# A change to a kernel

A Trainium2 kernel in Tile. Each change is traced through the code before it is run; then its result is given, and at the end why.

## The inputs

From the reference program:

~~~python
D_MODEL = 1024
BATCH = 1
SEQ = 512
DEPTH = 2
N_MIXERS = 2
N_SSD_LAYERS = (DEPTH + 1) // 2
N_HGRN_LAYERS = DEPTH // 2
SSD_EXPAND = 2
SSD_D_INNER = SSD_EXPAND * D_MODEL
SSD_HEAD_DIM = 64
SSD_N_HEADS = SSD_D_INNER // SSD_HEAD_DIM
SSD_N_GROUPS = 4
SSD_HEADS_PER_GROUP = SSD_N_HEADS // SSD_N_GROUPS
SSD_D_STATE = 128
SSD_CONV_WIDTH = 4
SSD_CHUNK = 128
SSD_BC_DIM = SSD_N_GROUPS * SSD_D_STATE
SSD_CONV_DIM = SSD_D_INNER + 2 * SSD_BC_DIM
SSD_IN_DIM = SSD_D_INNER + SSD_CONV_DIM + SSD_N_HEADS
HGRN_EXPAND = 128
HGRN_N_HEADS = D_MODEL // HGRN_EXPAND
HGRN_HEAD_V = D_MODEL // HGRN_N_HEADS
HGRN_CHUNK = 64
HGRN_IN_DIM = 4 * D_MODEL
D_FF = 4 * D_MODEL
PLE_DIM = 256
DEEPNORM_ALPHA = (2.0 * DEPTH) ** 0.25
DEEPNORM_BETA = (8.0 * DEPTH) ** -0.25
LN_EPS = 1e-5
RMS_EPS = 1e-5
kernel_name = "hybrid_ssd_hgrn2_deepnorm_trunk"
~~~

The reference program's inputs, by name, type and shape:

~~~text
x: float32 [1, 512, 1024]
p: float32 [2, 1, 512, 256]
ssd_w_in: float32 [1, 1024, 5152]
ssd_conv_w: float32 [1, 4, 3072]
ssd_conv_b: float32 [1, 3072]
ssd_dt_bias: float32 [1, 32]
ssd_a_log: float32 [1, 32]
ssd_d: float32 [1, 32]
ssd_norm_w: float32 [1, 2048]
ssd_w_out: float32 [1, 2048, 1024]
hgrn_w_in: float32 [1, 1024, 4096]
hgrn_lower_bounds: float32 [1, 1024]
hgrn_norm_w: float32 [1, 128]
hgrn_w_out: float32 [1, 1024, 1024]
ln_g: float32 [2, 2, 1024]
ln_b: float32 [2, 2, 1024]
mlp_w1: float32 [2, 1024, 4096]
mlp_w2: float32 [2, 4096, 1024]
ple_w_proj: float32 [2, 256, 1024]
ple_w_gate: float32 [2, 1024, 1024]
~~~

## The kernel

This version passes the check below. Parts that the changes do not touch are left out, as marked.

~~~python
from contextlib import ExitStack
import numpy as np
import concourse.bass as bass
from concourse import mybir
from concourse._compat import with_exitstack
F32 = mybir.dt.float32
F32R = mybir.dt.float32r
U8 = mybir.dt.uint8
AF = mybir.ActivationFunctionType
ALU = mybir.AluOpType
PSUM = bass.MemoryType.PSUM
P = 128
T = 512
NCH = 4
D = 1024
DI = 2048
NG = 4
FF = 4096
PLE = 256
ALPHA = 4.0 ** 0.25
EPS = 1e-5
LEAD = 100
RAWS = 3
FIRST = 1000
SOON = 40
TURN = 200
PERIODS = ("TTTTTTTT",) + 3 * ("TTQTQTQTQTQTQTQ",) + ("QQQQQQQ",)
SUMS = (150, 300, 300, 300)
JOBS = "q0 q1 v0 q2 q3 g0 q4 q5 v1 q6 q7 g1 o".split()
LEADIN = 6.0
GAPS = (6.0, 12.0, 9.0, 9.0), (11.0, 10.0, 10.0, 10.0), (12.0, 11.0, 11.0, 11.0), (10.0, 9.0, 5.0, 4.0), (4.0, 4.0, 5.0, 0.0)
CONSTS = dict(ident=P, triu=P, eps=1, convw=96, convb=24, dskip=16, snw=16, dtc=2, hlb=8, hnw=1)
@with_exitstack
def trunk(ctx: ExitStack, tc, a):
    nc = tc.nc
    pool = lambda name, bufs, **kw: ctx.enter_context(tc.tile_pool(name=name, bufs=bufs, **kw))
    cpool = pool("consts", 1)
    raws = pool("raws", RAWS)
    whip = pool("whip", 6)
    wlop = pool("wlop", 6)
    b8 = pool("b8", 9)
    accp = pool("accp", 1)
    w4 = pool("w4", 2)
    sm = pool("sm", 2)
    pad = pool("pad", 1)
    psj = pool("psj", 4, space=PSUM)
    pst = pool("pst", 1, space=PSUM)
    psy = pool("psy", 1, space=PSUM)
    psm = pool("psm", 1, space=PSUM)
    uid = [0]
    def nm(s):
        uid[0] += 1
        return f"{s}_{uid[0]}"
    def mk(p, shape, tag, dt=F32, **kw):
        return p.tile(list(shape), dt, tag=tag, name=nm(tag), **kw)
    def f32(t):
        return t.bitcast(F32)
    two = dict(cv=2, cm=2, cbm=2, pv=2)
    mlp = dict(r=8, blk=2, sg=2)
    bufs = dict(ssd=dict(two, xs=3, sz=3, btok=2, xdt=2, xw=2, ecs=2, ss=2), mlp0=mlp, hgrn=dict(qx=2, f=2, k=4, qo=2, qt=4, xc=2, gg=2, tot=4, sc=2, scd=2, btok=2), mlp1=mlp)
    phase = []
    def begin(name):
        if phase:
            phase[1].__exit__(None, None, None)
            phase.clear()
        phase.append(tc.tile_pool(name=name, bufs=1, reuse_waits="tile"))
        phase.append(phase[0].__enter__())
        phase.reverse()
        phase.append(bufs[name])
    def tmp(tag, shape, dt=F32):
        return mk(phase[0], shape, tag, dt, bufs=phase[2].get(tag, 1))
    def bank(p, tag):
        return mk(p, [P, T], tag)
    def bc(ap, axis, n):
        v = ap.unsqueeze(axis)
        shape = list(v.shape)
        shape[axis] = n
        return v.to_broadcast(shape)
    def unit(src, lead=LEAD):
        n = src.shape[1]
        with tc.high_priority(offset=lead):
            raw = mk(raws, [P, 1024], "raw")
            nc.sync.dma_start(raw[:, :n], src)
        return split(raw[:, :n], lead)
    def split(f, lead=LEAD):
        n = f.shape[1]
        with tc.high_priority(offset=lead):
            hi = mk(whip, [P, 1024], "whi", F32R)
            nc.scalar.copy(hi[:, :n], f)
            lo = mk(wlop, [P, 1024], "wlo", F32R)
            nc.vector.tensor_sub(lo[:, :n], f, f32(hi[:, :n]))
        return hi, lo
    def mm3(out, sh, sl, mh, ml, start, stop, **kw):
        nc.tensor.matmul(out, sh, mh, start=start, stop=False, **kw)
        nc.tensor.matmul(out, sh, ml, start=False, stop=False, **kw)
        nc.tensor.matmul(out, sl, mh, start=False, stop=stop, **kw)
    class Split:
        def __init__(self, n):
            self.hi = [mk(b8, [P, 4, T], "b8", F32R) for _ in range((n + 3) // 4)]
            self.lo = [mk(b8, [P, 4, T], "b8", F32R) for _ in range((n + 3) // 4)]
        def h(self, k, sl=slice(0, T)):
            return self.hi[k // 4][:, k % 4, sl]
        def l(self, k, sl=slice(0, T)):
            return self.lo[k // 4][:, k % 4, sl]
    def project(src, xs, ps, m=P, tok=slice(0, T)):
        hi, lo = src
        for k in range(8):
            c = slice(k * m, (k + 1) * m)
            mm3(ps[:m, tok], hi[:, c], lo[:, c], xs.h(k, tok), xs.l(k, tok), k == 0, k == 7)
    nc.gpsimd.memset(mk(pad, [P, 16], "pad"), 0.0)
    begin("ssd")
    acc = mk(accp, [P, NCH, D], "acc")
    zero = tmp("y", [P, P])
    with tc.high_priority(offset=FIRST + 100):
        nc.vector.memset(zero, 0.0)
        rest = bank(psm, "pm")
        for i in range(8):
            nc.tensor.matmul(rest[:, 0:P], zero, zero, start=True, stop=True)
    x_s = Split(8)
    early = [(mk(whip, [P, 4, 256], "whi", F32R), mk(wlop, [P, 4, 256], "wlo", F32R)) for _ in range(2)]
    with tc.high_priority(offset=FIRST):
        slots = [acc[:, k, 0:768] for k in range(4)]
        slots += [mk(w4, [P, 2, T], "ab"[k % 2]).rearrange("p a t -> p (a t)")[:, 0:768] for k in range(4)]
        for k in range(8):
            nc.sync.dma_start(slots[k], a["xw"][k])
            if k == 3:
                dtw = mk(raws, [P, 1024], "raw")
# ... lines 128 to 141 left out
    for name, n in CONSTS.items():
        cols[name] = cst[:, at : at + n]
        at += n
    ident, triu, eps = cols["ident"], cols["triu"], cols["eps"]
    convw = cols["convw"].rearrange("p (i k) -> p i k", k=4)
    convb, dskip, snw, hlb, hnw = (cols[n] for n in ("convb", "dskip", "snw", "hlb", "hnw"))
    dtc = cols["dtc"]
    ones_l = tmp("cm", [P, P])
    nc.gpsimd.memset(ones_l, 1.0)
    ones_s = mk(cpool, [P, 64], "ones_s")
    nc.gpsimd.memset(ones_s, 1.0 / 512)
    def ln_params(i):
        g = mk(w4, [P, D], "a")
        b = mk(w4, [P, D], "b")
        nc.sync.dma_start(g, a["ln"][2 * i : 2 * i + 1, :].to_broadcast([P, D]))
        nc.sync.dma_start(b, a["ln"][2 * i + 1 : 2 * i + 2, :].to_broadcast([P, D]))
        return g, b
    def layer_norm(c, gb, sums, junk):
        src = acc[:, c, :]
        mv = mk(sm, [P, 2], "lnmv")
        sd = mk(sm, [P, 1], "lnsd")
        if sums is None:
            st = mk(sm, [P, 2, 6], "lnst")
            for h in range(2):
                nc.vector.bn_stats(st[:, h, :], src[:, h * 512 : (h + 1) * 512])
            nc.vector.bn_aggr(mv, st.rearrange("p a b -> p (a b)"))
            nc.scalar.activation(sd, mv[:, 1:2], AF.Sqrt, bias=eps)
        else:
            nc.vector.tensor_scalar(mv[:, 0:1], sums[:, c, 0:1], sums[:, c, 1:2], -1.0 / D, ALU.add, ALU.mult)
            sq = mk(sm, [P, 2], "lnsq")
            for h in range(2):
                nc.scalar.activation(
# ... lines 174 to 176 left out
            nc.scalar.activation(sd, mv[:, 1:2], AF.Sqrt, scale=1.0 / D, bias=eps)
        rs = mk(sm, [P, 1], "lnrs")
        nc.vector.reciprocal(rs, sd)
        shift = ALU.subtract if sums is None else ALU.add
        nc.vector.scalar_tensor_tensor(src, src, mv[:, 0:1], gb[0], shift, ALU.mult)
        nc.vector.scalar_tensor_tensor(src, src, rs, gb[1], ALU.mult, ALU.add)
    def transpose_split(src, dst, c):
        sl = slice(c * P, (c + 1) * P)
        pts = bank(pst, "pt"), bank(psm, "pm")
        for q, pt in enumerate(pts):
            for j in range(4):
                k = 4 * q + j
                nc.tensor.transpose(pt[:, j * P : (j + 1) * P], src[:, k * P : (k + 1) * P], ident)
        for q, pt in enumerate(pts):
            v = pt.rearrange("p (j t) -> p j t", j=4)
            h = dst.hi[q][:, :, sl]
            with tc.high_priority(offset=TURN):
                nc.scalar.copy(h, v)
                nc.vector.tensor_sub(dst.lo[q][:, :, sl], v, f32(h))
    def out_part(units, n, xs, c, h, first, scale, last=False, sums=None):
        sl = slice(c * P, (c + 1) * P)
        ps = bank(psj, "pj")
        for k in range(n):
            hi, lo = units[k // 2]
            ks = slice((k % 2) * 512, (k % 2 + 1) * 512)
            mm3(ps, xs.h(k, sl), xs.l(k, sl), hi[:, ks], lo[:, ks], k == 0, k == n - 1)
        d = acc[:, c, h * 512 : (h + 1) * 512]
        with tc.high_priority(offset=SOON if last else 0):
            if scale is not None:
                nc.vector.scalar_tensor_tensor(d, ps, scale[:, c : c + 1], d, ALU.mult, ALU.add)
            elif sums is not None:
                nc.vector.tensor_tensor_reduce(d, ps, d, 1.0, 0.0, ALU.add, ALU.add, sums[:, c, h : h + 1])
            elif first:
                nc.vector.scalar_tensor_tensor(d, d, ALPHA, ps, ALU.mult, ALU.add)
            else:
                nc.vector.tensor_add(d, ps, d)
    def out_project(w, xs, first, after=None, turned=None, sums=None, scale=None):
        if after is not None:
            units = [unit(w[i]) for i in range(4)]
            for c in range(NCH):
                for h in range(2):
                    out_part(units[2 * h : 2 * h + 2], 4, xs, c, h, first, scale, True, sums)
                after(c)
                turned(c)
        else:
            for h in range(2):
                units = [unit(w[2 * h + i]) for i in range(2)]
                for c in range(NCH):
                    out_part(units, 4, xs, c, h, first, scale)
    def norm(i, junk=lambda: tmp("sg", [P, T])):
        gb = ln_params(i)
        h_s = Split(8)
        sums = mk(sm, [P, NCH, 2], "lnsum") if i else None
        def chunk(c):
            with tc.high_priority(offset=SOON if c < 2 or i % 2 == 0 else 0):
                layer_norm(c, gb, sums, junk)
        return h_s, chunk, lambda c: transpose_split(acc[:, c, :], h_s, c), sums
# ... lines 234 to 236 left out
        def put(name, f):
            hi, lo = blk[name][:, 0, ks, :], blk[name][:, 1, ks, :]
            nc.scalar.copy(hi, f)
            nc.vector.tensor_sub(lo, f, f32(hi))
# ... lines 241 to 251 left out
    def weight_sums(w, lead):
        t = [[None, None] for _ in range(4)]
        def load(i, u, src):
            t[i][u] = tmp("r", [P, 1024])
            nc.sync.dma_start(t[i][u], src)
# ... lines 257 to 267 left out
        return t
    def block_product(w, blk, lead, first, after=None, turns=None, sums=None):
        t1, t2, t3, t4 = weight_sums(w, lead)
        seen = set() if first else {(i, j) for i in range(2) for j in range(2)}
        banks = {}
        def product(x, f, name, start, i, j, turns=None):
            us = [split(v) if f in (t1, t2, t3, t4) else unit(v) for v in f]
            if start:
# ... lines 276 to 297 left out
            seen.add((i, j))
        p1 = lambda: product("a11", w[0][0], "x", True, 0, 0)
        p2 = lambda: product("a12", w[1][0], "z", True, 0, 0)
        p6 = lambda: product("s2", t2, "x", False, 1, 0)
        p7 = lambda: product("s3", t3, "y", True, 1, 1)
        p5 = lambda: product("s1", t1, "x", False, 1, 1)
        p4 = lambda: product("a22", t4, "y", False, 1, 0)
        p3 = lambda: product("s4", w[1][1], "x", False, 0, 1, turns)
        for f in (p1, p7, p6, p4, p5, p2, p3) if after else (p1, p2, p6, p7, p5, p4, p3):
            f()
            if after and f is p5:
                after(0), after(1)
            if after and f is p3:
                after(2), after(3)
            yield
    def mlp_and_gate(layer, h_s, last):
        w1, w2 = a[f"w1_{layer}"], a[f"w2_{layer}"]
        blocks = {}
        def hidden(g):
# ... lines 317 to 321 left out
            for p in range(2):
                tiles = [4 * (2 * g + r) + 2 * p + i for r in range(2) for i in range(2)]
                us = []
                if g == p == 0:
                    for m in tiles:
                        us.append((unit(w1[m]), bank(psj, "pj")))
                        project(us[-1][0], h_s, us[-1][1], tok=slice(0, 256))
                zs = []
                for r in range(2):
                    z = mk(w4, [P, 2, T], "ab"[r])
                    for i in range(2):
# ... lines 333 to 335 left out
                        else:
                            ps = bank(psj, "pj")
                            project(unit(w1[tiles[2 * r + i]]), h_s, ps)
                        nc.scalar.activation(z[:, i], ps, AF.Relu)
                        if i == 1:
                            nc.scalar.activation(z, z, AF.Square)
                            zs.append(z)
                            if r == 1:
                                half_blocks(blocks[g], *zs, p)
                        yield
        for g, period in enumerate(PERIODS):
            if g < 4:
                tiles = hidden(g)
            if g > 0:
# ... lines 350 to 357 left out
                w = [[[w2[8 * g - 8 + 4 * i + 2 * j + u] for u in range(2)] for j in range(2)] for i in range(2)]
                products = block_product(w, blocks.pop(g - 1), SUMS[g - 1], g == 1, *((after, lambda: turned(0), sums) if g == 4 else ()))
            for op in period:
                next(tiles if op == "T" else products)
        x_n = None if last else Split(8)
        late = []
        def turn(h, c):
            sl = slice(c * P, (c + 1) * P)
            pt = bank(pst, "pt")
            for j in range(4):
                nc.tensor.transpose(pt[:, j * P : (j + 1) * P], acc[:, c, h * 512 + j * P : h * 512 + (j + 1) * P], ident)
            v = pt.rearrange("p (j t) -> p j t", j=4)
            hh = x_n.hi[h][:, :, sl]
            nc.scalar.copy(hh, v)
            nc.vector.tensor_sub(x_n.lo[h][:, :, sl], v, f32(hh))
        pps = {}
        def proj(c, pu):
            pp = pps[c] = bank(*((psj, "pj") if c > 1 and pps else (psy, "py%d" % (c % 2))))
            for k in range(2):
                ks = slice(k * 512, (k + 1) * 512)
                mm3(pp, p_s[0][:, k, c * P : (c + 1) * P], p_s[1][:, k, c * P : (c + 1) * P], pu[0][:, ks], pu[1][:, ks], k == 0, k == 1)
        for h in range(2):
            pu = unit(a[f"wp_{layer}"][h])
            gu = [unit(a[f"wg_{layer}"][4 * h + j]) for j in range(4)]
            for c in range(NCH):
# ... lines 383 to 388 left out
                if h == 1:
                    proj(c, pu)
                pp = pps.pop(c)
                pg = bank(psj, "pj")
                sg = tmp("sg", [P, T])
                parts = 2 if last and h == 1 and c == NCH - 1 else 1
                for i in range(parts):
                    n = 512 // parts
                    if i:
                        pg = bank(psj, "pj")
                    cs = slice(i * n, (i + 1) * n)
                    for k in range(8):
                        ks = slice((k % 2) * 512 + i * n, (k % 2) * 512 + (i + 1) * n)
                        mh, ml = gu[k // 2][0][:, ks], gu[k // 2][1][:, ks]
                        mm3(pg[:, cs], h_s.h(k, sl), h_s.l(k, sl), mh, ml, k == 0, k == 7)
                        if h == 0 and c < 2 and k == 2:
                            turned(c + 2)
                    nc.scalar.activation(sg[:, cs], pg[:, cs], AF.Sigmoid)
# ... lines 407 to 409 left out
                    nc.vector.tensor_add(d, sg[:, cs], d)
                    if last:
                        nc.sync.dma_start(a["out"][c * P : (c + 1) * P, fs], d)
                while late:
                    late.pop(0)()
                if not last:
                    late.append(lambda h=h, c=c: turn(h, c))
        return x_n, late
    ps = bank(psj, "pj")
    first = [bank(psy, "py0"), bank(psy, "py1")]
    for k in range(8):
        if k == 6:
            for i in range(8):
                for c in range(NCH):
                    nc.tensor.matmul(
                        ps[32 * c : 32 * c + 32, 0:P],
                        dtw[:, 32 * i : 32 * i + 32],
                        slots[i][:, c * P : (c + 1) * P],
                        start=i == 0,
                        stop=i == 7,
                        skip_group_check=True,
                    )
        parts = [tuple(v[:, k % 4, i * P : (i + 1) * P] for v in early[k // 4]) for i in range(2)]
        if k == 0:
            for out, (hi, lo) in zip(first, parts):
                nc.tensor.matmul(out, hi, x_s.h(0), start=True, stop=False)
            for out, (hi, lo) in zip(first, parts):
                nc.tensor.matmul(out, lo, x_s.h(0), start=False, stop=False)
            for out, (hi, lo) in zip(first, parts):
                nc.tensor.matmul(out, hi, x_s.l(0), start=False, stop=False)
        else:
            for out, (hi, lo) in zip(first, parts):
                mm3(out, hi, lo, x_s.h(k), x_s.l(k), False, k == 7)
    row = lambda tag: tmp(tag, [P, P])
    dtb, alog = dtc[:, 0:1], dtc[:, 1:2]
    pre = ps[:, 0:P]
    ab = row("xs")
    nc.scalar.activation(ab, pre, AF.Abs, bias=dtb)
    nc.scalar.activation(ab, ab, AF.Exp, scale=-1.0)
    vb = row("sz")
    nc.vector.tensor_scalar(vb, pre, dtb, 0.0, ALU.add, ALU.max)
    up = row("cv")
    nc.vector.tensor_scalar_add(up, ab, 1.0)
    r1 = row("cbm")
    nc.vector.scalar_tensor_tensor(r1, up, -1.0, ab, ALU.add, ALU.subtract)
    ru = row("cbm")
    nc.vector.reciprocal(ru, up)
    nc.vector.tensor_mul(r1, r1, ru)
    nc.scalar.activation(up, up, AF.Ln)
    nc.vector.tensor_sub(up, up, r1)
    dt = row("xdt")
    nc.vector.tensor_add(dt, vb, up)
    ea = mk(cpool, [P, 1], "ea")
    nc.scalar.activation(ea, alog, AF.Exp)
    da = row("xs")
    nc.vector.tensor_scalar(da, dt, ea, -1.0, ALU.mult, ALU.mult)
    cs = row("y")
    nc.vector.tensor_tensor_scan(cs, ones_l, da, 0.0, ALU.mult, ALU.add)
    csd = a["csd"]
    for c in range(NCH):
        nc.sync.dma_start(csd[:, c * P : (c + 1) * P], cs[32 * c : 32 * c + 32, :])
    wt = row("sz")
    nc.scalar.activation(wt, cs, AF.Exp, scale=-1.0, bias=cs[:, P - 1 : P])
    nc.vector.tensor_mul(wt, wt, dt)
    def dt_tail():
        pt = bank(psm, "pm")
        for i, src in enumerate((dt, wt, cs)):
            nc.tensor.transpose(pt[:, i * P : (i + 1) * P], src, ident)
        t = mk(cpool, [P, 3, NCH, 32], "toks")
        nc.vector.tensor_copy(t, pt[:, : 3 * P].rearrange("p (i c h) -> p i c h", i=3, c=NCH))
        return [t[:, i] for i in range(3)]
    def conv_silu(ps, i, out):
        cv = tmp("cv", [P, T])
        nc.scalar.activation(cv, ps, AF.Identity, scale=convw[:, i, 3:4], bias=convb[:, i : i + 1])
        for k in range(3):
            d = 3 - k
            nc.vector.scalar_tensor_tensor(cv[:, d:], ps[:, : T - d], convw[:, i, k : k + 1], cv[:, d:], ALU.mult, ALU.add)
        nc.scalar.activation(out, cv, AF.Silu)
    wssd = a["wssd"]
    def projected(i):
        if i < 2:
            return first[i]
        ps = bank(psj, "pj")
        project(unit(wssd[i - 2]), x_s, ps)
        return ps
    def bc_group(g):
        bcm = []
        for which in range(2):
            ps = projected(10 * g + which)
            t = tmp(("bm", "cm")[which], [P, T])
            conv_silu(ps, 16 + 4 * which + g, t)
            bcm.append(t)
        return bcm
    def bc_prep(bcm, pt, spare):
        bm, cm = bcm
        for c in range(3):
            nc.tensor.transpose(pt[:, c * P : (c + 1) * P], bm[:, c * P : (c + 1) * P], ident)
        btok = tmp("btok", [P, 3, P])
        nc.scalar.copy(btok, pt[:, : 3 * P].rearrange("p (c n) -> p c n", c=3))
        pc = bank(psy, spare)
        for c in range(NCH):
            sl = slice(c * P, (c + 1) * P)
            nc.tensor.matmul(pc[:, sl], bm[:, sl], cm[:, sl], start=True, stop=True)
        cbm = tmp("cbm", [P, T])
        nc.vector.tensor_mul(
            cbm.rearrange("p (c l) -> p c l", c=NCH), pc.rearrange("p (c l) -> p c l", c=NCH), bc(triu, 1, NCH)
        )
        return btok, cbm, cm
    toks = []
    prep, live, decay = {}, {}, {}
    def x_part(j):
        ps = projected(10 * (j // 4) + 2 + 2 * (j % 4))
        xs = tmp("xs", [P, T])
        conv_silu(ps, j, xs)
        live[j] = [xs]
    def z_part(j):
        ps = projected(10 * (j // 4) + 3 + 2 * (j % 4))
        sz = tmp("sz", [P, T])
        nc.scalar.activation(sz, ps, AF.Silu)
        live[j].append(sz)
    def load_decay(j):
        csb = mk(w4, [P, 2, T], "a")
        nc.sync.dma_start(csb, bass.AP(tensor=csd.tensor, offset=csd.offset + 2 * j * T, ap=[[0, P], [T, 2], [1, T]]))
        decay[j] = csb
    def turn_x(j, pt):
        dt_tok, w_tok, cs_tok = toks
        xs = live[j][0]
        for c in range(NCH):
            nc.tensor.transpose(pt[:, c * P : (c + 1) * P], xs[:, c * P : (c + 1) * P], ident)
        hs = slice(2 * j, 2 * j + 2)
        ptv = pt.rearrange("p (c h q) -> p c h q", c=NCH, h=2)
        xw = tmp("xw", [P, 3, 2, 64])
        nc.vector.tensor_mul(xw, ptv[:, 0:3], bc(w_tok[:, 0:3, hs], 3, 64))
        xdt = tmp("xdt", [P, NCH, 2, 64])
        nc.vector.tensor_mul(xdt, ptv, bc(dt_tok[:, :, hs], 3, 64))
        live[j] += [xw, xdt]
    def decays(j):
        dt_tok, w_tok, cs_tok = toks
        csb = decay.pop(j)
        btok, cbm, cm = prep[j // 4]
        cd = mk(sm, [P, 2, NCH], "cd")
        nc.scalar.activation(cd, csb.rearrange("p h (c l) -> p h c l", c=NCH)[:, :, :, P - 1], AF.Exp)
        m = mk(w4, [P, 2, T], "b")
        for r in range(2):
            for c in range(NCH):
                sl = slice(c * P, (c + 1) * P)
                nc.vector.tensor_scalar(
                    m[:, r, sl], csb[:, r, sl], cs_tok[:, c, 2 * j + r : 2 * j + r + 1], 0.0, ALU.subtract, ALU.min
                )
        ecs = tmp("ecs", [P, 2, 3 * P])
        nc.scalar.activation(ecs, csb[:, :, P:], AF.Exp)
        nc.scalar.activation(m, m, AF.Exp)
        nc.vector.tensor_mul(m, m, bc(cbm, 1, 2))
        nc.vector.tensor_mul(ecs, ecs, bc(cm[:, P:], 1, 2))
        live[j] += [cd, m, ecs]
    def states(j):
        xs, sz, xw, xdt, cd, m, ecs = live[j]
        btok = prep[j // 4][0]
        pst_ = bank(psm, "pm")
        for c in range(3):
            nc.tensor.matmul(
                pst_[:, c * P : (c + 1) * P], btok[:, c, :], xw[:, c].rearrange("p h q -> p (h q)"), start=True, stop=True
            )
        pv = tmp("pv", [P, 3, 2, 64])
        stv = pst_[:, : 3 * P].rearrange("p (c h q) -> p c h q", c=3, h=2)
        with tc.high_priority(offset=LEAD + SOON):
            nc.vector.tensor_copy(pv[:, 0], stv[:, 0])
            for c in range(1, 3):
                nc.vector.tensor_mul(pv[:, c], pv[:, c - 1], bc(cd[:, :, c], 2, 64))
                nc.vector.tensor_add(pv[:, c], stv[:, c], pv[:, c])
        live[j].append(pv)
    def mixed(j):
        xs, sz, xw, xdt, cd, m, ecs, pv = live.pop(j)
        yd = bank(psy, "py%d" % (j % 2))
        for c in range(NCH):
            sl = slice(c * P, (c + 1) * P)
            for r in range(2):
                nc.tensor.matmul(yd[64 * r : 64 * r + 64, sl], xdt[:, c, r, :], m[:, r, sl], start=True, stop=c == 0)
            for r in range(2 if c else 0):
                nc.tensor.matmul(
                    yd[64 * r : 64 * r + 64, sl],
                    pv[:, c - 1, r, :],
                    ecs[:, r, (c - 1) * P : c * P],
                    start=False,
                    stop=True,
                )
        return yd, xs, sz
    ys, ss = {}, {}
    def finish(j, yd, xs, sz):
        g, i = j // 4, j % 4
        if i == 0:
            ys[g] = Split(4)
        y = tmp("y", [P, T])
        nc.vector.scalar_tensor_tensor(y, xs, dskip[:, j : j + 1], yd, ALU.mult, ALU.add)
        nc.vector.tensor_mul(y, y, sz)
        w = snw[:, j : j + 1]
        nc.scalar.activation(ys[g].h(i), y, AF.Copy, scale=w)
        nc.vector.scalar_tensor_tensor(ys[g].l(i), y, w, f32(ys[g].h(i)), ALU.mult, ALU.subtract)
        sq = tmp("ss" if i == 0 else "sq", [P, T])
        nc.scalar.activation(sq, y, AF.Square)
        if i == 0:
            ss[g] = sq
        else:
            nc.vector.tensor_add(ss[g], ss[g], sq)
    def rms_group(g, pr):
        for c in range(NCH):
            for r in range(0, P, 64):
                nc.tensor.matmul(
                    pr[r : r + 64, 64 * c : 64 * c + 64], ss[g][:, c * P + r : c * P + r + 64], ones_s, start=True, stop=True
                )
        ri = mk(sm, [P, NCH], "ri")
        nc.scalar.activation(ri, pr[:, : 64 * NCH].rearrange("p (c n) -> p c n", c=NCH)[:, :, 0], AF.Sqrt, bias=eps)
        nc.vector.reciprocal(ri, ri)
        return ri
    def pieces(g, ri):
        for h in range(2):
            units = [unit(a["wso"][4 * g + 2 * h + i]) for i in range(2)]
            for c in range(NCH):
                out_part(units, 4, ys[g], c, h, False, ri)
                yield
    outs = iter(())
    bcm = {}
    with tc.manual_schedule(engines={mybir.EngineType.PE}):
        for j in range(17):
            if j < 16:
                load_decay(j)
                if j % 4 == 0:
                    bcm[j // 4] = bc_group(j // 4)
                x_part(j)
            if j == 0:
                z_part(0)
                continue
            if j == 4:
                nc.sync.dma_start(acc, a["x"])
                for c in range(NCH):
                    nc.vector.tensor_scalar(acc[:, c, :], acc[:, c, :], ALPHA, None, ALU.mult)
            if j == 1:
                z_part(1)
                prep[0] = bc_prep(bcm[0], bank(pst, "pt"), "py0")
                toks.extend(dt_tail())
                turn_x(0, bank(psy, "py1"))
                decays(0)
                continue
            if j == 2:
                turn_x(1, bank(pst, "pt"))
                decays(1)
                states(0)
                z_part(2)
                states(1)
                finish(0, *mixed(0))
                turn_x(2, bank(pst, "pt"))
                decays(2)
                continue
            if j == 16:
                next(outs), next(outs)
            states(j - 1)
            done = mixed(j - 2)
            if j % 4 == 2 and j > 2:
                outs = pieces(j // 4 - 1, rms_group(j // 4 - 1, bank(psy, "py1")))
            finish(j - 2, *done)
            if j < 16:
                z_part(j)
                if j % 4 == 0:
                    prep[j // 4] = bc_prep(bcm[j // 4], bank(psm, "pm"), "py1")
                turn_x(j, bank(pst, "pt"))
                decays(j)
                next(outs, None), next(outs, None)
        next(outs)
        finish(15, *mixed(15))
        next(outs)
        for _ in outs:
            pass
    h_s, *after = norm(0)
    out_project(a["wso"][12:16], ys[3], False, *after, scale=rms_group(3, bank(psm, "pm")))
    begin("mlp0")
    x_s, late = mlp_and_gate(0, h_s, False)
    begin("hgrn")
    maskf = tmp("mf", [P, 32])
    nc.sync.dma_start(maskf, a["masks"][:, 0:32])
    masks = tmp("mu", [P, 112], U8)
    raw_masks = tmp("tot", [P, 256])
    nc.sync.dma_start(raw_masks[:, 0:112], a["masks"][:, 32:])
    nc.vector.tensor_copy(masks, raw_masks[:, 0:112])
    full = [tmp("sc", [P, NCH, P]) for _ in range(2)]
    for t in full:
        nc.gpsimd.memset(t, 0.0)
    lb0 = mk(cpool, [P, 8], "lb0")
    nc.vector.tensor_sub(lb0, hlb, hlb)
    nc.scalar.activation(lb0, lb0, AF.Exp)
    lbr = mk(cpool, [P, 8], "lbr")
    nc.vector.reciprocal(lbr, lb0)
    nc.vector.tensor_mul(lb0, lb0, lbr)
    lb = mk(cpool, [P, 8], "lb")
    nc.vector.tensor_sub(lb, lb0, lb0)
    lbc = mk(cpool, [P, 8], "lbc")
    nc.vector.tensor_scalar(lbc, lb, -1.0, 1.0, ALU.mult, ALU.add)
    def gated(i, which, by_chunk=False):
        name = "vg"[which]
        pair = [mk(w4, [P, NCH, 256], "ab"[which]) for _ in range(2 - i)]
        if i:
            if which == 0:
                made["last"] = mk(b8, [P, 2, NCH, 256], "b8")
            pair.append(made["last"][:, which])
        ps = {}
        def part(c, j, un):
            if j == 0:
                ps[c] = bank(psj, "pj")
            sl = slice(c * P, (c + 1) * P)
            for k in range(2):
                hi, lo = (v[:, k * 512 : (k + 1) * 512] for v in un)
                mm3(ps[c], x_s.h(2 * j + k, sl), x_s.l(2 * j + k, sl), hi, lo, j == k == 0, j == 3 and k == 1)
                yield 0.68
            if j == 3:
                for t, half in zip(pair, (0, 256)):
                    nc.scalar.activation(t[:, c, :], ps[c][:, half : half + 256], AF.Silu if which else AF.Copy)
        source = lambda j: unit(a["whvg"][8 * i + 4 * which + j])
# ... lines 726 to 730 left out
        else:
            for j in range(4):
                un = source(j)
                for c in range(NCH):
                    yield from part(c, j, un)
        made[name, 2 * i], made[name, 2 * i + 1] = pair
    def qf(h):
        ps = []
        for w in range(2):
            hi, lo = unit(a["whq"][2 * h + w])
            ps.append(bank(psj, "pj"))
            for k in range(8):
                c = slice(k * P, (k + 1) * P)
                mm3(ps[w], hi[:, c], lo[:, c], x_s.h(k), x_s.l(k), k == 0, k == 7)
                yield 0.68
            if w == 0:
                q = tmp("qx", [P, 32, 40])
                nc.scalar.copy(
                    q[:, :, 0:16].rearrange("p n (r j) -> p n r j", r=4), ps[0].rearrange("p (n j r) -> p n r j", n=32, r=4)
# ... lines 750 to 754 left out
        nc.scalar.activation(kk, ps[1], AF.Sigmoid, scale=-1.0)
        nc.scalar.activation(kk, kk, AF.Copy, scale=lbc[:, h : h + 1])
        made["q", h] = q, f, kk
    def out0():
        for h in range(2):
            units = [unit(a["who"][2 * h + i]) for i in range(2)]
            for c in range(NCH):
                sl = slice(c * P, (c + 1) * P)
                ps = bank(psj, "pj")
                for k in range(4):
                    hi, lo = units[k // 2]
# ... lines 766 to 770 left out
    def background():
        values = gated(0, 0, True)
        for _ in range(8):
            yield next(values)
        for f in late:
            f()
        for job in JOBS:
            i = int(job[1:] or 0)
            if job == "v0":
                yield from values
                continue
            yield from out0() if job == "o" else qf(i) if job[0] == "q" else gated(i, "vg".index(job[0]))
    made = {}
    bg = background()
    credit = [0.0]
    def need(*key):
        while key not in made:
            next(bg)
        return made[key]
    def fill(n):
        credit[0] += n
        while credit[0] > 0:
            n = next(bg, None)
            if n is None:
                return
            credit[0] -= n
    vec = nc.vector
    R = range(2)
    def scores(n):
        q, f, kk = zip(*(need("q", 2 * n + r) for r in R))
        own = lambda: [bank(psy, "py%d" % r) for r in R]
        groups = lambda t: t.rearrange("p (n j r) -> p n r j", n=32, r=4)
        rj = lambda t, r: t.rearrange("p n (r j) -> p n r j", r=r)
        fg = [groups(t) for t in f]
        small = [tmp("scd", [P, NCH, 32]) for r in R]
        for r in R:
            vec.tensor_mul(rj(q[r][:, :, 16:28], 3), rj(q[r][:, :, 4:16], 3), fg[r][:, :, 1:4, :])
# ... lines 808 to 810 left out
        def blocks(ps, base, n, moving):
            for r in R:
                for c in range(NCH):
                    for b in range(4):
                        ts = slice(128 * c + 32 * b, 128 * c + 32 * b + 32)
                        nc.tensor.matmul(
                            ps[r][32 * b : 32 * b + 32, base + n * c : base + n * c + n],
                            kk[r][:, ts],
                            moving(r, 4 * c + b),
                            start=True,
                            stop=True,
                        )
        def choose(view, at, psv):
            n = view.shape[3]
            m = masks[:, at : at + 8 * n].rearrange("p (g a b) -> p g a b", g=2, a=n)
            vec.copy_predicated(view, bc(m, 1, NCH), psv)
        pc = own()
        blocks(pc, 0, 80, lambda r, b: q[r][:, 2 * b : 2 * b + 2, :].rearrange("p n x -> p (n x)"))
        q4 = [tmp("qo", [P, 32, 28]) for r in R]
        tots = [tmp("tot", [P, 256]) for r in R]
        t4 = [t[:, 0:128] for t in tots]
        fr = [t.rearrange("p (n r) -> p n r", r=4) for t in f]
        for r in R:
            out = q4[r][:, :, 0:16].rearrange("p n (j r) -> p n r j", r=4)
            f0 = fg[r][:, :, 0, :]
            for i, (at, step) in enumerate(((0, 16), (28, 8))):
                for e in range(2):
                    vec.tensor_mul(out[:, :, 2 * i + e, :], q[r][:, :, at + step * e : at + step * e + 4], f0)
# ... lines 839 to 859 left out
        pc = own()
        blocks(pc, 0, 56, lambda r, b: q4[r][:, 2 * b : 2 * b + 2, :].rearrange("p n x -> p (n x)"))
        qt = [tmp("qt", [P, T]) for r in R]
# ... lines 863 to 888 left out
        xc = [tmp("xc", [P, NCH, 3, 32]) for r in R]
# ... lines 890 to 904 left out
        pc = [t.rearrange("p (c l) -> p c l", c=NCH) for t in own()]
# ... lines 906 to 918 left out
        tot = []
# ... lines 920 to 940 left out
        kk, qt, tot, small = made["tail", n]
        s = halves[n // 2]
        spare = lambda: [bank(pst, "pt"), bank(psm, "pm")]
        pt = spare()
# ... lines 945 to 993 left out
        pt = spare()
# ... lines 995 to 1019 left out
        for _ in bg:
# ... lines 1021 to 1041 left out
def _tiles_m(w):
    k, m = w.shape
    return np.ascontiguousarray(w.reshape(k // P, P, m // P, P).transpose(2, 1, 0, 3)).reshape(m // P, P, k)
def _tiles_g(w):
    k = w.shape[0]
    v = w.reshape(k // 512, 2, 2, P, 2, 512).transpose(0, 4, 1, 3, 2, 5)
    return np.ascontiguousarray(v).reshape(k // 128, P, D)
def _tiles_h(w):
    k = w.shape[0]
    v = w.reshape(k // 256, 2, P, 2, 512).transpose(3, 0, 2, 1, 4)
    return np.ascontiguousarray(v).reshape(k // 128, P, D)
def _cols(v):
    return np.ascontiguousarray(v.reshape(-1, P).T)
def _rows(v):
    return np.ascontiguousarray(v.reshape(-1, P, v.shape[1]).transpose(1, 0, 2))
def kernel(**inputs):
# ... lines 1058 to 1076 left out
    dtc = np.tile(np.stack([g["ssd_dt_bias"][0], g["ssd_a_log"][0]], axis=1), (4, 1))
# ... lines 1078 to 1111 left out
    for name, v in arrays.items():
        v = np.ascontiguousarray(v)
        feeds[f"in_{name}"] = v
        args[name] = nc.dram_tensor(f"in_{name}", v.shape, mybir.dt.from_np(v.dtype), kind="ExternalInput").ap()
    args["csd"] = nc.dram_tensor("csd", (32, T), F32).ap()
    args["out"] = nc.dram_tensor("out_0", (T, D), F32, kind="ExternalOutput").ap()
# ... lines 1118 to 1122 left out
~~~

## The check

Each version is built for the chip and then run in the instruction-level simulator with its race detector on. The run must end, and the outputs must be finite and agree with the reference within bounds. A version can fail by a data race, a semaphore race, a deadlock, NaN or inf, wrong values, a read of memory that it has not written, or a refusal by the build. The simulator fills memory that was never written with NaN and refuses most reads of bytes that still belong to an earlier tile. Tile gives a tile its slot at its first write; tiles of one tag take their slots in the order in which the code first writes them, while other ready work may be reordered; a deadlock over slots is found when the kernel is built. The race detector takes semaphore waits and drains, with what follows from them, as order. Queue order serves between TensorE's matmuls and transposes, except in the row-tile case below; on another engine it does not order a compute instruction's write after an earlier compute instruction's read, whatever the distance. It also counts as data races, when nothing orders them, two engines on one PSUM bank and 32-partition quadrant, reads included; two matmuls from different row tiles of one tiling mode into one bank and quadrant; and two Pool instructions in which different Q7 cores both read or both write the same 16 partitions, the cores being counted from each operand's start partition. A wait on an engine's compute instruction covers its earlier compute instructions. Most reads of SBUF or PSUM bytes last written under another tensor's name are refused, padding included.

## Change 1, to the kernel above

~~~diff
--- before.py
+++ after.py
@@ -55,9 +55,9 @@
         return p.tile(list(shape), dt, tag=tag, name=nm(tag), **kw)
     def f32(t):
         return t.bitcast(F32)
-    two = dict(cv=2, cm=2, cbm=2, pv=2)
+    two = dict(cv=2, cm=2)
     mlp = dict(r=8, blk=2, sg=2)
-    bufs = dict(ssd=dict(two, xs=3, sz=3, btok=2, xdt=2, xw=2, ecs=2, ss=2), mlp0=mlp, hgrn=dict(qx=2, f=2, k=4, qo=2, qt=4, xc=2, gg=2, tot=4, sc=2, scd=2, btok=2), mlp1=mlp)
+    bufs = dict(ssd=dict(two, xs=4, sz=4, xdt=2, ecs=2, ss=2), mlp0=mlp, hgrn=dict(qx=2, f=2, k=4, qo=2, qt=4, xc=2, gg=2, tot=4, sc=2, scd=2, btok=2), mlp1=mlp)
     phase = []
     def begin(name):
         if phase:
@@ -452,7 +452,7 @@
     nc.vector.tensor_scalar_add(up, ab, 1.0)
     r1 = row("cbm")
     nc.vector.scalar_tensor_tensor(r1, up, -1.0, ab, ALU.add, ALU.subtract)
-    ru = row("cbm")
+    ru = row("btok")
     nc.vector.reciprocal(ru, up)
     nc.vector.tensor_mul(r1, r1, ru)
     nc.scalar.activation(up, up, AF.Ln)
@@ -500,13 +500,12 @@
             conv_silu(ps, 16 + 4 * which + g, t)
             bcm.append(t)
         return bcm
-    def bc_prep(bcm, pt, spare):
+    def bc_prep(bcm, pt, pc):
         bm, cm = bcm
         for c in range(3):
             nc.tensor.transpose(pt[:, c * P : (c + 1) * P], bm[:, c * P : (c + 1) * P], ident)
         btok = tmp("btok", [P, 3, P])
         nc.scalar.copy(btok, pt[:, : 3 * P].rearrange("p (c n) -> p c n", c=3))
-        pc = bank(psy, spare)
         for c in range(NCH):
             sl = slice(c * P, (c + 1) * P)
             nc.tensor.matmul(pc[:, sl], bm[:, sl], cm[:, sl], start=True, stop=True)
@@ -516,7 +515,7 @@
         )
         return btok, cbm, cm
     toks = []
-    prep, live, decay = {}, {}, {}
+    prep, live, decay, pair = {}, {}, {}, {}
     def x_part(j):
         ps = projected(10 * (j // 4) + 2 + 2 * (j % 4))
         xs = tmp("xs", [P, T])
@@ -526,28 +525,35 @@
         ps = projected(10 * (j // 4) + 3 + 2 * (j % 4))
         sz = tmp("sz", [P, T])
         nc.scalar.activation(sz, ps, AF.Silu)
-        live[j].append(sz)
+        if j in live:
+            live[j].insert(1, sz)
+        return sz
     def load_decay(j):
         csb = mk(w4, [P, 2, T], "a")
         nc.sync.dma_start(csb, bass.AP(tensor=csd.tensor, offset=csd.offset + 2 * j * T, ap=[[0, P], [T, 2], [1, T]]))
         decay[j] = csb
-    def turn_x(j, pt):
+    def turn_pair(k, pts):
         dt_tok, w_tok, cs_tok = toks
-        xs = live[j][0]
-        for c in range(NCH):
-            nc.tensor.transpose(pt[:, c * P : (c + 1) * P], xs[:, c * P : (c + 1) * P], ident)
-        hs = slice(2 * j, 2 * j + 2)
-        ptv = pt.rearrange("p (c h q) -> p c h q", c=NCH, h=2)
-        xw = tmp("xw", [P, 3, 2, 64])
-        nc.vector.tensor_mul(xw, ptv[:, 0:3], bc(w_tok[:, 0:3, hs], 3, 64))
-        xdt = tmp("xdt", [P, NCH, 2, 64])
-        nc.vector.tensor_mul(xdt, ptv, bc(dt_tok[:, :, hs], 3, 64))
-        live[j] += [xw, xdt]
+        xw = tmp("xw", [P, 3, 2, 2, 64])
+        pair[k] = [xw, mk(sm, [P, 2, 2, NCH], "cd")]
+        for t, pt in enumerate(pts):
+            xs = live[2 * k + t][0]
+            for c in range(NCH):
+                nc.tensor.transpose(pt[:, c * P : (c + 1) * P], xs[:, c * P : (c + 1) * P], ident)
+        views = [pt.rearrange("p (c h q) -> p c h q", c=NCH, h=2) for pt in pts]
+        for t, v in enumerate(views):
+            j = 2 * k + t
+            nc.vector.tensor_mul(xw[:, :, t], v[:, 0:3], bc(w_tok[:, 0:3, 2 * j : 2 * j + 2], 3, 64))
+        for t, v in enumerate(views):
+            j = 2 * k + t
+            xdt = tmp("xdt", [P, NCH, 2, 64])
+            nc.vector.tensor_mul(xdt, v, bc(dt_tok[:, :, 2 * j : 2 * j + 2], 3, 64))
+            live[j].append(xdt)
     def decays(j):
         dt_tok, w_tok, cs_tok = toks
         csb = decay.pop(j)
         btok, cbm, cm = prep[j // 4]
-        cd = mk(sm, [P, 2, NCH], "cd")
+        cd = pair[j // 2][1][:, j % 2]
         nc.scalar.activation(cd, csb.rearrange("p h (c l) -> p h c l", c=NCH)[:, :, :, P - 1], AF.Exp)
         m = mk(w4, [P, 2, T], "b")
         for r in range(2):
@@ -561,25 +567,25 @@
         nc.scalar.activation(m, m, AF.Exp)
         nc.vector.tensor_mul(m, m, bc(cbm, 1, 2))
         nc.vector.tensor_mul(ecs, ecs, bc(cm[:, P:], 1, 2))
-        live[j] += [cd, m, ecs]
-    def states(j):
-        xs, sz, xw, xdt, cd, m, ecs = live[j]
-        btok = prep[j // 4][0]
-        pst_ = bank(psm, "pm")
+        live[j] += [m, ecs]
+    def states(k):
+        xw, cd = pair[k]
+        btok = prep[k // 2][0]
+        ps = bank(pst, "pt"), bank(psm, "pm")
+        st = [ps[c // 2][:, c % 2 * 256 : c % 2 * 256 + 256] for c in range(3)]
         for c in range(3):
-            nc.tensor.matmul(
-                pst_[:, c * P : (c + 1) * P], btok[:, c, :], xw[:, c].rearrange("p h q -> p (h q)"), start=True, stop=True
-            )
-        pv = tmp("pv", [P, 3, 2, 64])
-        stv = pst_[:, : 3 * P].rearrange("p (c h q) -> p c h q", c=3, h=2)
+            nc.tensor.matmul(st[c], btok[:, c, :], xw[:, c].rearrange("p t h q -> p (t h q)"), start=True, stop=True)
+        pv = tmp("pv", [P, 3, 2, 2, 64])
+        st = [v.rearrange("p (t h q) -> p t h q", t=2, h=2) for v in st]
         with tc.high_priority(offset=LEAD + SOON):
-            nc.vector.tensor_copy(pv[:, 0], stv[:, 0])
+            nc.vector.tensor_copy(pv[:, 0], st[0])
             for c in range(1, 3):
-                nc.vector.tensor_mul(pv[:, c], pv[:, c - 1], bc(cd[:, :, c], 2, 64))
-                nc.vector.tensor_add(pv[:, c], stv[:, c], pv[:, c])
-        live[j].append(pv)
+                nc.vector.tensor_mul(pv[:, c], pv[:, c - 1], bc(cd[:, :, :, c], 3, 64))
+                nc.vector.tensor_add(pv[:, c], st[c], pv[:, c])
+        pair[k].append(pv)
     def mixed(j):
-        xs, sz, xw, xdt, cd, m, ecs, pv = live.pop(j)
+        xs, sz, xdt, m, ecs = live.pop(j)
+        pv = pair[j // 2][2][:, :, j % 2]
         yd = bank(psy, "py%d" % (j % 2))
         for c in range(NCH):
             sl = slice(c * P, (c + 1) * P)
@@ -613,10 +619,7 @@
             nc.vector.tensor_add(ss[g], ss[g], sq)
     def rms_group(g, pr):
         for c in range(NCH):
-            for r in range(0, P, 64):
-                nc.tensor.matmul(
-                    pr[r : r + 64, 64 * c : 64 * c + 64], ss[g][:, c * P + r : c * P + r + 64], ones_s, start=True, stop=True
-                )
+            nc.tensor.matmul(pr[:, 64 * c : 64 * c + 64], ss[g][:, c * P : (c + 1) * P], ones_s, start=True, stop=True)
         ri = mk(sm, [P, NCH], "ri")
         nc.scalar.activation(ri, pr[:, : 64 * NCH].rearrange("p (c n) -> p c n", c=NCH)[:, :, 0], AF.Sqrt, bias=eps)
         nc.vector.reciprocal(ri, ri)
@@ -629,56 +632,65 @@
                 yield
     outs = iter(())
     bcm = {}
+    def some(n):
+        for _ in range(n):
+            next(outs)
+    PIECES = {3: (2, 2), 4: (2, 2), 5: (2, 2), 6: (2, 2)}
     with tc.manual_schedule(engines={mybir.EngineType.PE}):
-        for j in range(17):
-            if j < 16:
+        bcm[0] = bc_group(0)
+        for j in range(2):
+            load_decay(j)
+            x_part(j)
+            z_part(j)
+        prep[0] = bc_prep(bcm[0], bank(pst, "pt"), bank(psy, "py0"))
+        toks.extend(dt_tail())
+        turn_pair(0, (bank(psy, "py1"), bank(psj, "pj")))
+        for k in range(1, 9):
+            i, j = 2 * k, 2 * k + 1
+            mine, theirs = PIECES.get(k, (0, 0))
+            decays(i - 2)
+            if k < 8:
+                if k in (4, 6):
+                    bcm[k // 2] = bc_group(k // 2)
+                x_part(i)
+            else:
+                finish(13, *held[:2], z_part(13))
+                z_part(14)
+            states(k - 1)
+            if k in (3, 5, 7):
+                outs = pieces(k // 2 - 1, rms_group(k // 2 - 1, bank(psj, "pj")))
+            decays(i - 1)
+            some(mine)
+            if k < 8:
+                load_decay(i)
+                x_part(j)
                 load_decay(j)
-                if j % 4 == 0:
-                    bcm[j // 4] = bc_group(j // 4)
-                x_part(j)
-            if j == 0:
-                z_part(0)
-                continue
-            if j == 4:
+            some(theirs)
+            if k == 1:
+                bcm[1] = bc_group(1)
+            elif k < 7:
+                z_part(i - 2)
+                z_part(i - 1)
+            elif k == 7:
+                z_part(12)
+            else:
+                z_part(15)
+                some(4)
+            if k == 2:
                 nc.sync.dma_start(acc, a["x"])
                 for c in range(NCH):
                     nc.vector.tensor_scalar(acc[:, c, :], acc[:, c, :], ALPHA, None, ALU.mult)
-            if j == 1:
-                z_part(1)
-                prep[0] = bc_prep(bcm[0], bank(pst, "pt"), "py0")
-                toks.extend(dt_tail())
-                turn_x(0, bank(psy, "py1"))
-                decays(0)
-                continue
-            if j == 2:
-                turn_x(1, bank(pst, "pt"))
-                decays(1)
-                states(0)
-                z_part(2)
-                states(1)
-                finish(0, *mixed(0))
-                turn_x(2, bank(pst, "pt"))
-                decays(2)
-                continue
-            if j == 16:
-                next(outs), next(outs)
-            states(j - 1)
-            done = mixed(j - 2)
-            if j % 4 == 2 and j > 2:
-                outs = pieces(j // 4 - 1, rms_group(j // 4 - 1, bank(psy, "py1")))
-            finish(j - 2, *done)
-            if j < 16:
-                z_part(j)
-                if j % 4 == 0:
-                    prep[j // 4] = bc_prep(bcm[j // 4], bank(psm, "pm"), "py1")
-                turn_x(j, bank(pst, "pt"))
-                decays(j)
-                next(outs, None), next(outs, None)
-        next(outs)
-        finish(15, *mixed(15))
-        next(outs)
-        for _ in outs:
-            pass
+            done = [mixed(i - 2), (mixed(i - 1))] if k != 7 else [mixed(12)]
+            if k == 7:
+                live[13].insert(1, None)
+                held = mixed(13)
+            if k < 8:
+                if k % 2 == 0:
+                    prep[k // 2] = bc_prep(bcm[k // 2], bank(psj, "pj"), bank(psj, "pj"))
+                turn_pair(k, (bank(pst, "pt"), bank(psm, "pm")))
+            for t, d in enumerate(done):
+                finish(i - 2 + t, *d)
+        some(4)
     h_s, *after = norm(0)
     out_project(a["wso"][12:16], ys[3], False, *after, scale=rms_group(3, bank(psm, "pm")))
     begin("mlp0")
~~~

### Trace

1. The diff in order.
   - `two`/`bufs`: in the ssd phase cbm, pv, btok and xw drop to 1 buffer; xs and sz rise to 4.
   - `ru` moves to tag "btok".
   - `bc_prep` takes the bank `pc` from its caller.
   - A dict `pair` is added. `z_part` inserts at index 1 and returns `sz`.
   - `turn_x` becomes `turn_pair`: one xw [P,3,2,2,64] and one cd [P,2,2,4] for two j's, with two PSUM banks.
   - `decays` writes half of the pair's cd.
   - `states(k)` handles a pair, using banks "pt" and "pm".
   - `mixed` slices the pair's pv.
   - `rms_group` uses one 128-column matmul per c.
   - The main loop runs over pairs, k = 1..8, with new piece counts and a held `mixed(13)`.

2. Tags xs and sz. The rows `ab` and `da`, then xs0 and xs1, take the first four xs slots. At k=1, xs2 and xs3 take the slots of `ab` and `da`, both finished before any chunk work. At k=2, xs4 and xs5 need xs0 and xs1, last read by `finish(0)` and `finish(1)` at the end of k=1. At k=7, xs12..xs15 are live together, which is four of four. For sz, the rows `vb` and `wt` come before sz0 and sz1, and two new tiles per trip follow the earlier finishes. At k=8, sz13, sz14 and sz15 join sz12, which `finish(12)` has already read. No cycle appears.

3. Tags with one buffer. btok: `ru` is read by `tensor_mul(r1, r1, ru)`, before `bc_prep` writes btok0. btok1 is written at the end of k=2, after `states(1)` has been emitted, the last reader of btok0. btok2 comes at k=4, after `states(3)`. cbm: `r1` ends at `tensor_sub(up, up, r1)`; cbm0's last reader is `decays(3)` at k=2, ahead of `bc_prep` for group 1. xw: xw(k) is written at the end of trip k, and its predecessor was read in `states(k - 1)` earlier in that trip. pv: pv(k-1) is written at trip k, and pv(k-2) was last read by `mixed` in trip k-1. Each single slot is returned before its next first write.

4. The "cm" tag with two buffers: `ones_l`, cm0, cm1 (k=1), cm2 (k=4), cm3 (k=6). cm2 needs cm0, whose last reader is `decays(3)` at k=2. cm3 needs cm1, last read by `decays(7)` at k=4. bm1 follows the reads of bm0 in `bc_prep`. These close.

5. Operand order in `live`. For j=0, `[xs]` becomes `[xs, sz]`, then xdt, m and ecs are appended, matching `xs, sz, xdt, m, ecs = live.pop(j)`. For j=2, `z_part` comes at k=2 when `live` holds `[xs, xdt, m, ecs]`, and `insert(1, sz)` gives the same order. For j=13, `None` is inserted, `held[:2]` is yd and xs, and `z_part(13)` returns its tile even though `live` no longer has 13. The yd in py1 is consumed at k=8 before `mixed(15)` takes py1.

6. Piece counts. `pieces` yields 8 times. Starting at k=3 and k=5, trips (3,4) and (5,6) each call 2+2+2+2 = 8. Starting at k=7, nothing is drawn until `some(4)` at k=8 and the final `some(4)`, again 8. No StopIteration arises. `rms_group` at k=3 needs ss[0], complete after `finish(3)` at k=2. Its matmul puts 128 output partitions and 64 columns within one bank, which is legal.

7. Does `states` see a complete cd? The tile is made in `turn_pair` by `mk(sm, [P, 2, 2, NCH], "cd")`, with nothing written there. The only writer is in `decays(j)`: `cd = pair[j // 2][1][:, j % 2]` followed by the Exp activation. So `decays(2k)` fills the t=0 half and `decays(2k+1)` fills the t=1 half.

8. Run the loop at k=1: i=2, j=3. The emitted order is `decays(i - 2)` = `decays(0)`, then `x_part(2)`, `states(0)`, `decays(i - 1)` = `decays(1)`. `states(0)` takes `xw, cd = pair[0]` and issues `tensor_mul(pv[:, c], pv[:, c - 1], bc(cd[:, :, :, c], 3, 64))` for c=1 and 2. `cd[:, :, :, c]` has shape [P,2,2], so both t halves are read. The t=1 half is written only by `decays(1)`, which the code emits afterwards.

9. Could scheduling repair this? Tile tracks dependencies in the order the code writes them, so the activation in `decays(1)` is a write after the read by `states(0)`; it is held behind that read, not put ahead of it. The priority block around the multiplies only raises the readers. `manual_schedule` names only the PE and moves nothing in front. The `live` and `pair` dicts hold no earlier fill either. The half is therefore read unwritten on every schedule.

10. What do those bytes hold? The first cd tile takes a fresh slot in `sm`, whose "cd" tag belongs to this use alone in the printed code. The t=1 half, 8 floats per partition, has never been written. Simulator memory of that kind is NaN. At k=3, cd(2) takes the slot of cd(0), and `states(2)` would read t=1 bytes belonging to the earlier tile, which is refused by itself. A middle trip, k=4, orders `decays(6)`, `states(3)`, `decays(7)`, and the last, k=8, orders `decays(14)`, `states(7)`, `decays(15)`: the same shape throughout.

11. Remaining places, briefly. In `states`, `st[0]` and `st[1]` share the "pt" bank with `start=True` on each. The Trainium skill's PSUM page says the flag clears bits and not data, and each output is a single matmul on disjoint columns, so the values survive. The two banks are read by Vector only after the matmuls, through Tile's waits. The new Vector multiplies take one PSUM input and one SBUF input, which is legal. Space: xs and sz add 4 KiB; cbm and btok give back 2 and 1.5 KiB; xw and pv keep their totals. Growth is small and the total cannot be formed. Deciding lines in the left-out parts do not touch cd.

12. Weighing. Slots, operand order and piece counts close. The cd read in `states(k - 1)` ahead of `decays(i - 1)` does not, and it is certain on every schedule, from the first pair on. The forecast is a failure by reading memory never written. NaN on the way is the second name for the same event, should the simulator report the value and not the read.

Verdict before the run: it reads memory that it has not written, or goes out of bounds (chance of passing: 4 in 100).

### Result

The version read memory that it had not written, or went out of bounds.

~~~text
RuntimeError: Attempt to read data for sbuf tensor cd_71_467 (id: 63) accessed memory that's partially uninitialized
~~~

## Trying a fix

Steps 8 to 10 found this fault. The tensor in the message, `cd_71_467`, is a pair's "cd" tile, and "partially uninitialized" fits its unwritten t=1 half. Both halves must be written before `states`; `turn_pair` can do so, since both `decay` entries are loaded by then.

~~~diff
--- before.py
+++ after.py
@@ -536,5 +536,9 @@
         dt_tok, w_tok, cs_tok = toks
         xw = tmp("xw", [P, 3, 2, 2, 64])
-        pair[k] = [xw, mk(sm, [P, 2, 2, NCH], "cd")]
+        cd = mk(sm, [P, 2, 2, NCH], "cd")
+        for t in range(2):
+            ends = decay[2 * k + t].rearrange("p h (c l) -> p h c l", c=NCH)[:, :, :, P - 1]
+            nc.scalar.activation(cd[:, t], ends, AF.Exp)
+        pair[k] = [xw, cd]
         for t, pt in enumerate(pts):
             xs = live[2 * k + t][0]
@@ -554,6 +558,4 @@
         csb = decay.pop(j)
         btok, cbm, cm = prep[j // 4]
-        cd = pair[j // 2][1][:, j % 2]
-        nc.scalar.activation(cd, csb.rearrange("p h (c l) -> p h c l", c=NCH)[:, :, :, P - 1], AF.Exp)
         m = mk(w4, [P, 2, T], "b")
         for r in range(2):
~~~

Each `turn_pair(k)` follows both `load_decay` calls and precedes `states(k)`, so all 16 values per partition are written first. The "a" slots return after `decays` as before, and cd(k) reuses a slot last read by `states(k - 2)`. No tile grows. The build already accepted the version's space and slots; what remains is a value fault or race hidden behind the stopped run, though operand order, pieces and the held `mixed(13)` recount correctly. Chance of passing: 88 in 100.

The patched version passed the check.

The run confirms that filling both halves of cd in `turn_pair` is enough: no second fault showed, and the slots, operand order and piece counts held in the check; the patched version was not run on a chip. It cures the fault. It adds no wait between engines on purpose and keeps the change whole, giving up only that each Exp of cd is emitted with its own `decays(j)`. No other printed place needs mending.

## Why change 1 failed

The rule is the check's own: a version can fail by a read of memory that it has not written. In the kernel before the change each j had its own cd, written whole in `decays(j)`, and `states(j)` followed `decays(j)`; that protected these lines.

The message names only the tile, so `states(0)` at c=1 is the likely reader.

A chip would be harmed: by the code, leftover bytes would scale the carried state of each pair's odd j, which is two heads, from `pv[:, 1]` on. No chip run is shown.

The trace in hindsight. Step 8 decided it, with steps 7 and 9 supporting. Recounted: the unwritten half is 2 × 4 = 8 floats per partition; the piece counts give 8 per group; xs and sz add 4 KiB against 3.5 KiB returned by cbm and btok. Step 11 is loose on operands: one PSUM and one SBUF input fits the multiplies in `turn_pair`, while those in `states` read pv and cd, both in SBUF, which is legal too. Step 2's "two new tiles per trip" for sz does not hold at k=1 (none), k=7 (one) and k=8 (three); its slots still close. Step 11's "left-out parts do not touch cd" rests on unseen lines. The result settles step 12's doubt whether NaN or the refused read shows first: the read was refused. Step 10's stale-tile read at k=3 was not reached; the patched version does not have it, since every pair's cd is filled in its `turn_pair`.

To carry over. When per-item tiles are merged into one tile for a pair and the loop is reordered, check that the writer of each part is emitted before the first read that touches that part.
